# A change to a kernel

A Trainium2 kernel in Tile. Each change is traced through the code before it is run; then its result is given, and at the end why.

## The inputs

From the reference program:

~~~python
D_MODEL = 1024
BATCH = 1
SEQ = 256
DEPTH = 2
N_HEADS_A = 8
HEAD_DIM_A = 64
KV_LATENT = 256
IDX_HEADS = 8
IDX_DIM = 64
TOPK_MAX = 256
Q_BLOCK = 128
SSM_D_INNER = 1024
SSM_HEADS = 16
SSM_HEAD_DIM = SSM_D_INNER // SSM_HEADS
SSM_GROUPS = 2
SSM_STATE = 128
SSM_CONV = 4
SSM_CHUNK = 128
SC_WIDTH = D_MODEL
SC_CONV = 3
D_FF = -(-8 * D_MODEL // (3 * 256)) * 256
EPS = 1e-6
A_SIZES = (N_HEADS_A * HEAD_DIM_A, KV_LATENT, IDX_HEADS * IDX_DIM, IDX_DIM, IDX_HEADS)
B_SIZES = (SSM_D_INNER, SSM_D_INNER + 2 * SSM_GROUPS * SSM_STATE, SSM_HEADS)
D_IN_EVEN = sum(A_SIZES) + sum(B_SIZES)
D_OUT_EVEN = N_HEADS_A * HEAD_DIM_A + SSM_D_INNER
DEPTH_2 = 1
HEAD_DIM = 64
FOX_HEADS = 8
SWA_HEADS = 8
SWA_KV_HEADS = 2
SWA_GROUP = SWA_HEADS // SWA_KV_HEADS
WINDOW = 128
ROPE_THETA = 10000.0
N_GROUPS = 8
EXPERTS_PER_GROUP = 8
N_EXPERTS = N_GROUPS * EXPERTS_PER_GROUP
TOP_K = 2
D_EXPERT = D_MODEL // 2
MOE_BLOCK = 128
FOX_W = FOX_HEADS * HEAD_DIM
N_IN = sum(IN_SPLITS)
def setup_inputs(seed=0):
    out = dict(first_inputs(seed))
    for name, value in second_inputs(seed + 1).items():
        if name != "x":
            out[name + "_2"] = value
    return out
def setup_inputs(seed=0):
    import zlib
    import numpy as np
    out = dict(_drawn_inputs(seed))
    spreads = {}
    factors = {'l0_kv_norm': 5.283,
     'l1_ffn_norm': 3.944,
     'b_gate_2': 8.0,
     'attn_sinks_2': 5.156,
     'b_group_2': 8.0,
     'b_expert_2': 7.894,
     'l0_conv_b': 2.671,
     'l0_ssm_norm': 3.369}
    for name, (base, spread) in spreads.items():
        noise = np.random.default_rng([zlib.crc32(name.encode()), seed]).standard_normal(out[name].shape)
        drawn = base * np.exp(spread * noise) if base else spread * noise
        out[name] = __import__('jax').numpy.asarray(drawn.astype(out[name].dtype))
    for name, factor in factors.items():
        out[name] = (out[name] * factor).astype(out[name].dtype)
    return out
~~~

## The kernel

This version passes the check below. Parts that the changes do not touch are left out, as marked.

~~~python
from contextlib import ExitStack
import itertools
import numpy as np
import concourse.bass as bass
import concourse.tile as tile
from concourse import mybir
F32 = mybir.dt.float32
F32R = mybir.dt.float32r
BF16 = mybir.dt.bfloat16
I32 = mybir.dt.int32
AF = mybir.ActivationFunctionType
ALU = mybir.AluOpType
AX = mybir.AxisListType
PSUM = bass.MemoryType.PSUM
P = 128
T = 256
D = 1024
KT = D // P
# ... lines 19 to 25 left out
NE = 64
# ... lines 27 to 30 left out
NLATE1 = 10
NSLOT = 11
HURRY = 40
NWARM = 20
# ... lines 35 to 44 stand in the diff
    ("tri", 128), ("ones", 128), ("invf", 32), ("part8", 3), ("head8", 8),
    ("g_ffn0", 8), ("g_c1", 8), ("c1w", 24), ("g_ffn1", 8), ("g_attn2", 8),
    ("g_final", 8), ("bgate", 16), ("bforget", 8), ("sinks", 8),
]
# ... lines 49 to 52 left out
def offsets(cols):
    at, o = {}, 0
    for n, w in cols:
# ... lines 56 to 64 left out
HALVES = (((0, 512), (512, 1024)),) * 2
QUARTERS = (0, 256), (512, 768), (256, 512), (768, 1024)
class Turn:
    units = HALVES
    def __init__(self, net, gain, head=None):
        self.net, self.gain = net, gain
        self.head = lambda: head and head(self)
        self.xh = net.xt.tile([P, KT, T], F32R, tag="xh", name="xh")
        self.xl = net.xt.tile([P, KT, T], F32R, tag="xl", name="xl")
        self.ss = net.sm.tile([P, 2], F32, tag="ss", name="ss")
    def part(self, b, cols):
        net, nc = self.net, self.net.nc
        k0, k1 = (c // P for c in cols)
        ps = net.flip(b, range(k0, k1))
        ks, dst, n = slice(k0, k1), slice(b * P, b * P + P), k1 - k0
        xg = net.xt.tile([P, 4, P], F32, tag="xg", name="xg", bufs=2)[:, :n]
        nc.vector.tensor_tensor(xg, ps, self.gain[:, ks, None].to_broadcast([P, n, P]), op=ALU.mult)
        nc.scalar.activation(self.xh[:, ks, dst], xg, AF.Copy)
        nc.vector.tensor_tensor(self.xl[:, ks, dst], xg, self.xh[:, ks, dst].bitcast(F32), op=ALU.subtract)
    def use(self, b, cols):
        pass
    def done(self, b):
        self.net.square(self.ss, b)
    def rstd(self):
        return self.net.rstd_of(self.net.sm, self.ss, 2, D, "rstd")
class FinalTurn(Turn):
    def __init__(self, net):
        super().__init__(net, net.gain2)
        self.ss2 = net.sm.tile([P, 2], F32, tag="ss", name="ss2")
# ... lines 94 to 96 left out
        self.net.nc.vector.tensor_tensor(x, x, self.net.fn, op=ALU.mult)
        self.net.square(self.ss2, b)
class Routing:
    units = HALVES[0], QUARTERS
    def head(self):
        pass
    def __init__(self, net):
        self.net, mp = net, net.moe
        self.wr = net.wr
# ... lines 106 to 122 stand in the diff
        net, nc = self.net, self.net.nc
        if not cols[0]:
            self.ps[b] = net.wk()
# ... lines 126 to 161 stand in the diff
        self.dbg = dbg or {}
        self.ringslot = None
    def dump(self, name, ap):
        if name in self.dbg:
            self.nc.sync.dma_start(self.dbg[name], ap)
    def c(self, name, a=0, b=None):
        cst, (o, w) = next((t, at[name]) for t, at in ((self.kept, KO), (self.cst, DO), (self.cst0, LO)) if name in at)
        return cst[:, o + a:o + (w if b is None else b)]
# ... lines 170 to 172 left out
    def chunk(self, src, n=1024):
# ... lines 174 to 180 left out
        hi = self.parts.tile([P, 1024], F32R, tag="whi", name="whi")
        lo = self.parts.tile([P, 1024], F32R, tag="wlo", name="wlo")
        nc.scalar.activation(hi[:, :n], raw[:, :n], AF.Copy)
        nc.vector.tensor_tensor(lo[:, :n], raw[:, :n], hi[:, :n].bitcast(F32), op=ALU.subtract)
        return hi, lo
    def mm3(self, ps, sh, sl, mh, ml, start, stop, **kw):
        mm = self.nc.tensor.matmul
        mm(ps, sh, mh, start=start, stop=False, **kw)
        mm(ps, sh, ml, start=False, stop=False, **kw)
        mm(ps, sl, mh, start=False, stop=stop, **kw)
    def acc(self):
        return self.psA.tile([P, 512], F32, tag="acc", name="acc")
    def wk(self):
        return self.psB.tile([P, 512], F32, tag="wk", name="wk")
    def btype(self, srcs, xh, xl, first=None, ps=None):
        ps = self.acc() if ps is None else ps
# ... lines 197 to 202 left out
    def rstd_of(self, pool, x, n, width, name):
        nc = self.nc
        r = pool.tile([P, n], F32, tag=name, name=name) if isinstance(name, str) else name
        nc.vector.tensor_scalar(r, x, 1.0 / width, EPS, op0=ALU.mult, op1=ALU.add)
        nc.gpsimd.tensor_tensor(r, r, self.mhalf[:, :n], op=ALU.pow)
        return r
    def row_of(self, cols, dst):
        n = len(cols)
        ps = self.wk()
        for i, col in enumerate(cols):
            self.nc.tensor.matmul(ps[:, i * P:(i + 1) * P], col.to_broadcast([P, P]), self.c("ident"),
                                  start=True, stop=True)
        self.nc.scalar.copy(dst, ps[:, :n * P])
    def out_chunk(self, src, accs, yh, yl, kt, first):
        hi, lo = self.chunk(src)
        for b in range(2):
            for half in range(2):
                sl = slice(half * 512, half * 512 + 512)
                self.mm3(accs[b][half], yh[:, kt, b * P:b * P + P], yl[:, kt, b * P:b * P + P],
                         hi[:, sl], lo[:, sl], first, False)
    def residual(self, accs, b, cols, scale=None):
        nc, (c0, c1) = self.nc, cols
# ... lines 225 to 229 left out
    def out_last(self, srcs, ys, accs, first, turn, scale=None, loaded=None):
        parts = [self.chunk(src) for src in srcs]
        if loaded:
            loaded()
        units = turn.units if turn else HALVES
        for b in range(2):
            for cols in units[b]:
                half, n, sl = cols[0] // 512, 0, slice(*cols)
                for (hi, lo), (yh, yl, kt) in zip(parts, ys):
                    self.mm3(accs[b][half][:, cols[0] - 512 * half:cols[1] - 512 * half],
                             yh[:, kt, b * P:b * P + P], yl[:, kt, b * P:b * P + P],
                             hi[:, sl], lo[:, sl], first and n == 0, n == len(ys) - 1,
                             skip_group_check=cols[0] % 512 > 0)
# ... lines 243 to 252 left out
        for cols in units[1]:
# ... lines 254 to 262 left out
        junk = self.xt.tile([P, D], BF16, tag="xg", name="junk", bufs=2)
        self.nc.scalar.activation(junk, self.x[:, b], AF.Square, accum_out=ss[:, b:b + 1])
    def flip(self, b, ks):
        ps = self.wk()
        for i, k in enumerate(ks):
            self.nc.tensor.transpose(ps[:, i * P:i * P + P], self.x[:, b, k * P:k * P + P], self.c("ident"))
        return ps[:, :P * len(ks)].rearrange("p (k t) -> p k t", t=P)
    def parts16(self, pool, ps, mask, n, name):
# ... lines 271 to 273 left out
        rest = pool.tile([3 * n, T], F32, name=name + "_r")
        nc.vector.tensor_copy(b[0], ps)
        nc.vector.tensor_tensor(rest, ps, b[0], op=ALU.subtract)
# ... lines 277 to 282 left out
    def rows(self, rstd):
        rb = self.sm.tile([P, T], F32, tag="rb", name="rb")
        self.row_of([rstd[:, 0:1], rstd[:, 1:2]], rb)
        return rb
# ... lines 287 to 289 left out
    def attend(self, pool, b, qT, kT, v, vcol, mask, oh, ol, bias=None, sinks=None):
# ... lines 291 to 307 left out
        def softmax(hs, rows, ps):
# ... lines 309 to 314 left out
            pt = pool.tile([P, 2, T], F32, tag="at_p", name="at_p", bufs=4)
# ... lines 316 to 326 left out
        def values(pairs):
            pTs = []
            for hs, rows, pt in pairs:
                tp = self.wk()
                for j in range(2):
                    for s in range(nb):
                        i = j * nb + s
                        nc.tensor.transpose(tp[:, i * P:i * P + P], pt[:, j, s * P:s * P + P], self.c("ident"))
                pT = pool.tile([P, 4, P], F32, tag="at_pT", name="at_pT", bufs=3)
                nc.scalar.copy(pT[:, :2 * nb].rearrange("p a t -> p (a t)"), tp[:, :2 * nb * P])
                pTs.append(pT)
            for j in range(2):
                for s in range(nb):
                    for (hs, rows, _), pT in zip(pairs, pTs):
                        h = hs[j]
                        nc.tensor.matmul(oT[rows, (h // 2) * P:(h // 2) * P + P], v[:, s, vcol(h):vcol(h) + 64],
                                         pT[:, j * nb + s], start=s == 0, stop=s == nb - 1)
        done = [scores(q4) for q4 in range(2)]
        oT = self.wk()
# ... lines 346 to 349 left out
        nc.scalar.activation(oh[:, :4, dst], o3, AF.Copy)
        nc.vector.tensor_tensor(ol[:, :4, dst], o3, oh[:, :4, dst].bitcast(F32), op=ALU.subtract)
    def begin(self, ctx, dense):
        tc = self.tc
        kp = ctx.enter_context(tc.tile_pool(name="kept", bufs=1))
        self.psB = ctx.enter_context(tc.tile_pool(name="psB", bufs=4, space=PSUM))
        self.kept = kp.tile([P, NKEPT], F32, name="kept")
        self.kept16 = kp.tile([P, NKEPT16], BF16, name="kept16")
        self.mhalf = kp.tile([P, 4], F32, name="mhalf")
# ... lines 359 to 365 stand in the diff
        self.m_swa = cp.tile([P, T], BF16, name="m_swa")
    def load_consts(self, op):
        nc, d = self.nc, self.d
        nc.sync.dma_start(self.cst, d["cst"])
# ... lines 370 to 372 left out
        nc.vector.tensor_scalar(self.negI, self.c("ident"), -BIG, None, op0=ALU.mult)
# ... lines 374 to 380 left out
    def layer0(self, turn):
        tc, nc, d = self.tc, self.nc, self.d
        with ExitStack() as ctx:
            op = ctx.enter_context(tc.tile_pool(name="l0", bufs=1))
            xh = self.xt.tile([P, KT, T], F32R, tag="xh", name="xh")
            xl = self.xt.tile([P, KT, T], F32R, tag="xl", name="xl")
# ... lines 387 to 391 left out
            nc.scalar.activation(warm, self.mhalf, AF.Copy)
            idle = op.tile([P, 256], BF16, name="idle")
            nc.vector.memset(idle, 0.0)
            self.busy(idle, NWARM, idle[:, :P])
            g0 = []
            for q in range(4):
                if q % 2 == 0:
                    xr = self.ring.tile([P, 1024], F32, tag="raw", name="xr")
                sl = slice(q % 2 * 512, q % 2 * 512 + 512)
# ... lines 401 to 412 left out
            ss = self.sm.tile([P, 2], F32, tag="ss", name="ss")
            self.square(ss, 0)
            junk = self.xt.tile([P, D], BF16, tag="xg", name="junk", bufs=2)
            nc.vector.scalar_tensor_tensor(junk, self.x[:, 1], 1.0, self.x[:, 1], op0=ALU.mult, op1=ALU.mult,
                                           accum_out=ss[:, 1:2])
            rstd = self.rstd_of(self.sm, ss, 2, D, "rstd")
# ... lines 419 to 432 left out
            with tc.tile_pool(name="dsa", bufs=1) as dp:
# ... lines 434 to 456 left out
                    junk = self.xt.tile([P, D], BF16, tag="xg", name="junk", bufs=2)
                    nc.scalar.activation(junk[:, :256], ckv[:, b], AF.Square, accum_out=ssk[:, b:b + 1])
                nc.vector.tensor_tensor(ikT, accs[2][:, :T], rb, op=ALU.mult)
                rk = self.rstd_of(self.sm, ssk, 2, 256, "rk")
# ... lines 461 to 551 left out
        ps = self.wk()
# ... lines 553 to 559 left out
        ps = self.wk()
# ... lines 561 to 611 left out
    def mamba(self, ctx, xs, zs, cb, dt, decays, yah, yal, turn):
        tc, nc, d, cv = self.tc, self.nc, self.d, self.cv
        mp = ctx.enter_context(tc.tile_pool(name="mam", bufs=1))
# ... lines 615 to 621 left out
                    nc.tensor.transpose(ps[:, i * P:i * P + P], xs[:, g * 4 + i, b * P:b * P + P], self.c("ident"))
# ... lines 623 to 628 left out
        ss = mp.tile([P, 4], F32, name="ssg")
# ... lines 630 to 661 left out
        def project(c0, uh, ul, k0, scale, turn=None):
# ... lines 663 to 678 left out
        nc.scalar.activation(e, t, AF.Exp, scale=-1.0)
# ... lines 680 to 701 left out
    def ffn(self, turn, w, nxt):
        tc, nc, d = self.tc, self.nc, self.d
        with tc.tile_pool(name="ffn", bufs=2) as fp:
            rstd = turn.rstd()
# ... lines 706 to 751 left out
            last = step(new)
# ... lines 753 to 756 left out
    def layer1(self, turn, nxt):
        tc, nc, d = self.tc, self.nc, self.d
        with tc.tile_pool(name="l1", bufs=2) as lp:
# ... lines 760 to 795 left out
    def angles(self, pool):
# ... lines 797 to 801 left out
        cs = self.cpool.tile([P, 2, 2, 32], F32, name="cs")
# ... lines 803 to 817 left out
        self.cs = cs
# ... lines 819 to 828 left out
    def mixer(self, turn):
        tc, nc, d = self.tc, self.nc, self.d
        gates_pool = tc.tile_pool(name="b2", bufs=1)
        with gates_pool as gp:
# ... lines 833 to 835 left out
            with tc.tile_pool(name="att2", bufs=1) as ap:
                xh, xl = turn.xh, turn.xl
                r1, ss = turn.rstd(), turn.ss2
# ... lines 839 to 888 left out
                        nc.tensor.transpose(tp[:, i * P:i * P + P], ro[:, i * P:i * P + P], self.c("ident"))
# ... lines 890 to 931 left out
            for i in range(2):
                for s in range(2):
                    if i == 0 and s == 1:
                        self.slot(NMID - 1, mid[NMID - 1])
                    for j in range(2):
# ... lines 937 to 939 left out
                        for m in range(2):
                            c0 = m * P
# ... lines 942 to 946 left out
                for j in range(2):
                    sl = slice(4 * i + 2 * j, 4 * i + 2 * j + 2)
                    g = gates[0][:, sl]
                    nc.vector.tensor_tensor(g, g, gates[1][:, sl], op=ALU.add)
                    nc.scalar.activation(mh[:, sl], g, AF.Copy)
                    nc.vector.tensor_tensor(ml[:, sl], g, mh[:, sl].bitcast(F32), op=ALU.subtract)
# ... lines 953 to 957 left out
        last = range(8 - NLAST, 8)
        self.out_last([d["b2_out"][c] for c in last], [(mh, ml, c) for c in last], accs, False, turn,
# ... lines 960 to 962 left out
    def slot(self, i, t=None):
# ... lines 964 to 967 left out
        parts = 4 if i == 3 * NE - 1 else 1
        n = 4096 // parts
        for c in range(parts):
            self.nc.sync.dma_start(t[:, c * n:c * n + n], self.d["wx"][e, w, :, c * n:c * n + n])
        self.pieces[i] = t
    def open_moe(self):
        self.moe = self.outer.enter_context(self.tc.tile_pool(name="moe", bufs=1, side="right", reuse_waits="tile"))
        self.wr = self.moe.tile([P, KT, 72], F32, name="wr")
        self.nc.sync.dma_start(self.wr, self.d["w_rout"])
# ... lines 977 to 989 stand in the diff
        for i in ids:
            self.slots[i] = pool
            tiles[i] = pool.tile([P, 4096], F32, tag=f"w{i}", name=f"w{i}")
# ... lines 993 to 1000 left out
    def route(self, rp, lg):
# ... lines 1002 to 1004 left out
        nc.vector.tensor_reduce(gm[:, :, 0], lg[:, :, :8], axis=AX.X, op=ALU.max)
        grp = self.take(rp, lg[:, :, :8], gm, "grp")
        t4 = rp.tile([P, 2, 8, 8], F32, name="t4")
        sel = rp.tile([P, 2, 8], F32, name="rsel")
        for b in range(2):
            nc.vector.scalar_tensor_tensor(t4[:, b], grp[:, b, :, None].to_broadcast([P, 8, 8]), TAKEN,
                                           lg[:, b, 8:].rearrange("p (g j) -> p g j", g=8),
                                           op0=ALU.is_equal, op1=ALU.mult)
        nc.vector.tensor_reduce(sel, t4.rearrange("p b g j -> p b j g"), axis=AX.X, op=ALU.add)
        top = rp.tile([P, 2, 8], F32, name="top")
        v12 = rp.tile([P, 2, 8], F32, name="v12")
        for b in range(2):
            nc.vector.max(top[:, b], sel[:, b])
        self.busy(self.x[:, 0, :256], 2, top.rearrange("p b j -> p (b j)"))
# ... lines 1019 to 1029 left out
        rk = rp.tile([P, 2, NE], F32, name="rk")
        ps = self.wk()
# ... lines 1032 to 1036 left out
        self.rk = rk
        self.dump("rk", rk)
        self.chosen = lg, gm, grp, sel, top, ex, og4, eb
    def gates(self, rp):
        nc = self.nc
        lg, gm, grp, sel, top, ex, og4, eb = self.chosen
# ... lines 1043 to 1053 left out
        rev = self.c("rev")
        for b in range(2):
            nc.vector.scalar_tensor_tensor(o1[:, b], sel[:, b], top[:, b, 0:1], rev, op0=ALU.is_equal, op1=ALU.mult)
        nc.vector.tensor_reduce(ix, o1, axis=AX.X, op=ALU.max)
# ... lines 1058 to 1073 left out
        gt = rp.tile([P, 2, NE], F32, name="gt")
# ... lines 1075 to 1078 left out
        self.gt = gt
        self.dump("gt", gt)
        ps = self.wk()
        for b in range(2):
            nc.tensor.matmul(ps[:NE, 0:1], eb[:, b], self.c16("ones", 0, 1), start=b == 0, stop=b == 1)
        thr = rp.tile([NE, 7], F32, name="thr")
        more = rp.tile([NE, 1], F32, name="more")
        more16 = rp.tile([NE, 1], BF16, name="more16")
        nc.vector.tensor_scalar(thr, self.c("iota4", 0, 7)[:NE], 32.0, None, op0=ALU.mult)
        nc.vector.tensor_scalar(thr, thr, ps[:NE, 0:1], 0.0, op0=ALU.is_lt, op1=ALU.add, accum_out=more)
        nc.vector.tensor_copy(more16, more)
        ps = self.wk()
        mb = more16.to_broadcast([NE, P])
        nc.tensor.matmul(ps[:, :NE], mb, self.c16("stri")[:NE, :NE], start=True, stop=True)
        nc.tensor.matmul(ps[:, NE:2 * NE], mb, self.c16("tri")[:NE, :NE], start=True, stop=True)
        self.ends = rp.tile([P, NE], F32, name="ends")
        nc.vector.tensor_copy(self.ends, ps[:, NE:2 * NE])
        key = rp.tile([P, 2, NE], F32, name="key")
        kv = rp.tile([P, 2, NE], F32, name="kv")
        nc.vector.scalar_tensor_tensor(key, ps[:, None, :NE].to_broadcast([P, 2, NE]), 32.0, self.rk,
                                       op0=ALU.mult, op1=ALU.add)
        nc.vector.tensor_scalar(kv, self.rk, 33.0, None, op0=ALU.is_ge)
        nc.vector.scalar_tensor_tensor(key, key, -32.0, kv, op0=ALU.add, op1=ALU.mult)
        for i in range(2):
            nc.vector.tensor_tensor(kv, key, es[i], op=ALU.mult)
            nc.vector.tensor_reduce(self.keys[:, i], kv, axis=AX.X, op=ALU.add)
        self.nmore = rp.tile([1, 1], I32, name="nmore")
        nc.vector.tensor_copy(self.nmore, self.ends[0:1, NE - 1:NE])
    def gather(self, dest, sel, n):
        nc = self.nc
        per = 512 // n
        for j0 in range(0, 8, per):
# ... lines 1111 to 1145 stand in the diff
        p5 = pt[:, :256].rearrange("p (f g n) -> p f g n", f=2, g=2)
        sl = pool.tile([P, 2, 64], F32, tag="sl", name="sl", bufs=2)
        nc.scalar.activation(sl, p5[:, :, 0], AF.Silu)
# ... lines 1149 to 1191 stand in the diff
                    nc.tensor.matmul(ps[32 * c:32 * c + 32, :256], xe[:, j, e % 4 * 32:e % 4 * 32 + 32],
                                     w13[j // 4][:, o:o + 256], start=j == 0, stop=j == 7,
                                     tile_position=(0, 32 * c))
        for e in range(NE):
            last = e == NE - 1
            if e % 4 == 0:
                xe = self.moe.tile([P, 8, P], F32, tag="xe", name="xe", bufs=2)
                if e:
                    gather(e, 4, xe)
                else:
                    gather(0, 1, xe[:, :, :32])
            if e not in h1:
                up(e)
            if e == 0:
# ... lines 1206 to 1216 stand in the diff
                self.busy(h.rearrange("p f n -> p (f n)"), 8)
            if last:
                self.finish(mp, h, w2, dg, fn)
                break
            ps = self.wk()
# ... lines 1222 to 1231 stand in the diff
            if e == NE // 2 - 1:
                self.further(mp)
            if e == NE - 3:
                s = (3 * NE - NSLOT) % NSLOT
                fn = self.slots[s].tile([P, 4096], F32, tag=f"w{s}", name="fn2")[:, :D]
                for half in range(2):
                    g = self.c("g_fin2", 4 * half, 4 * half + 4)
                    self.row_of([g[:, k:k + 1] for k in range(4)], fn[:, half * 512:half * 512 + 512])
    def busy(self, rhs, n, lhs=None):
        lhs = self.c("ident") if lhs is None else lhs
        ps = self.wk()[:lhs.shape[-1], :rhs.shape[-1]]
        for _ in range(n):
            self.nc.tensor.matmul(ps, lhs, rhs, start=True, stop=True)
    def down(self, ps, h, w2, k, c):
        o = c * 1024 + k * 256
        self.nc.tensor.matmul(ps[32 * c:32 * c + 32, :256], h[:, k % 2, (k // 2) * 32:(k // 2) * 32 + 32],
                              w2[:, o:o + 256], start=k == 0, stop=k == 3, tile_position=(0, 32 * c))
    def further(self, mp):
# ... lines 1250 to 1254 left out
        with tc.If(n > 0), tc.For_i(0, n, 1):
            ne = mp.tile([1, NE], F32, name="ne")
# ... lines 1257 to 1259 left out
            nc.vector.tensor_copy(ei, ef)
            r = nc.sync.value_load(ei[0:1, 0:1], min_val=0, max_val=NE - 1)
            io = mp.tile([P, P], F32, name="io")
            c32 = mp.tile([P, 1], F32, name="c32")
# ... lines 1264 to 1282 stand in the diff
                    w = mp.tile([P, 512], F32, tag="mw", name="mw")
                    src = d["wx"][bass.ds(r, 1), j // 4].rearrange("e p n -> p (e n)")
                    o = i * 2048 + j % 4 * 512
                    nc.sync.dma_start(w, src[:, o:o + 512])
# ... lines 1287 to 1293 stand in the diff
                for i in range(2):
                    w = mp.tile([P, 512], F32, tag="mw", name="mw")
                    nc.sync.dma_start(w.rearrange("p (c n) -> p c n", c=2), src[:, 2 * i:2 * i + 2, k])
                    for c in (2 * i, 2 * i + 1):
                        nc.tensor.matmul(ps[32 * c:32 * c + 32, :256],
# ... lines 1299 to 1305 stand in the diff
        nc = self.nc
        fn = fn.rearrange("p (c n) -> p c n", c=4)
# ... lines 1308 to 1314 stand in the diff
            ps = self.wk()
            for k in range(4):
                for c in range(c0, c1):
                    self.down(ps, h, w2, k, c)
            nc.vector.tensor_copy(y[32 * c0:32 * c1], ps[32 * c0:32 * c1, :256])
        def add(c0, c1):
            self.combine(y, dT, range(c0, c1), True)
            for c in range(c0, c1):
                for b in range(2):
                    junk = mp.tile([P, 256], BF16, tag="junkf", name="junkf", bufs=2)
                    nc.scalar.activation(junk, res[c][b], AF.Square, accum_out=ss[:, b, c:c + 1])
                if c < 3:
                    for b in range(2):
                        nc.vector.tensor_tensor(os[b][:, c], res[c][b], fn[:, c], op=ALU.mult)
# ... lines 1329 to 1332 left out
        nc.vector.tensor_reduce(s2, ss, axis=AX.X, op=ALU.add)
        r = self.rstd_of(mp, s2, 2, D, "rf")
        def scale(b, c0, c1):
            o = os[b][:, c0:c1]
            if b:
                nc.scalar.activation(o, o, AF.Copy, scale=r[:, 1:2])
            else:
                nc.vector.tensor_scalar(o, o, r[:, 0:1], None, op0=ALU.mult)
        for c0 in (0, 2):
            for b in range(2):
                if c0:
                    scale(b, 2, 3)
# ... lines 1345 to 1348 left out
                nc.sync.dma_start(self.out[b * P:b * P + P, 256 * c0:256 * c0 + 512], os[b][:, c0:c0 + 2].rearrange("p c n -> p (c n)"))
def build(tc, d, out, dbg=None):
    net = Net(tc, d, out, dbg)
    with ExitStack() as ctx:
        net.outer = ctx
        with ExitStack() as dense:
            net.begin(ctx, dense)
            net.xt = dense.enter_context(tc.tile_pool(name="xt", bufs=1))
            with ExitStack() as bufs2:
                net.xt = bufs2.enter_context(tc.tile_pool(name="xt", bufs=1))
                with ExitStack() as accs:
                    net.psA = accs.enter_context(tc.tile_pool(name="psA", bufs=4, space=PSUM))
                    with ExitStack() as bufs:
                        net.ring = bufs.enter_context(tc.tile_pool(name="ring", bufs=6))
                        net.parts = bufs.enter_context(tc.tile_pool(name="parts", bufs=6))
# ... lines 1364 to 1371 left out
                    net.parts = bufs2.enter_context(tc.tile_pool(name="parts2", bufs=3, reuse_waits="tile"))
                    net.open_slots("early", range(NEARLY))
                    net.ringslot = net.open_slots("ringslot", [NRING], False)[NRING]
                    net.turns = itertools.cycle(range(4))
                    rt = net.mixer(turn)
                psR = ctx.enter_context(tc.tile_pool(name="psR", bufs=1, space=PSUM))
                net.res = [psR.tile([P, 512], F32, name=f"res{c}") for c in range(4)]
# ... lines 1379 to 1389 stand in the diff
                                        net.x[:, :, 256 * c:256 * c + 256], start=True, stop=False,
                                        skip_group_check=True)
        net.open_slots("late", range(NLATE1, NSLOT))
        net.moe2 = ctx.enter_context(tc.tile_pool(name="moe2", bufs=1, side="right", reuse_waits="tile"))
        net.experts()
def b_tiles(w):
    n = w.shape[1] // P
    return np.ascontiguousarray(w.reshape(KT, P, n, P).transpose(2, 1, 0, 3).reshape(n, P, 1024))
def a_tiles(w, m=512):
    n = w.shape[1] // m
    return np.ascontiguousarray(w.reshape(4, 2, P, n, m).transpose(3, 0, 2, 1, 4).reshape(4 * n, P, 2 * m))
def o_tiles(w):
    return np.ascontiguousarray(w.reshape(-1, P, 1024))
def kcols(g):
    return g.reshape(-1, P).T
def rep(v):
    return np.broadcast_to(v.reshape(1, -1), (P, v.size))
def layouts(i):
    f = np.float32
    d = {}
    d["x"] = np.ascontiguousarray(i["x"].reshape(2, P, D).transpose(1, 0, 2))
    d["xT"] = np.ascontiguousarray(i["x"].reshape(T, KT, P).transpose(2, 1, 0).reshape(P, KT * T))
# ... lines 1412 to 1415 left out
    cst = {
        "ident": np.eye(P, dtype=f), "tri": (k <= l).astype(f), "stri": (k < l).astype(f),
# ... lines 1418 to 1421 left out
        "rev": rep(np.arange(8, 0, -1, dtype=f)), "iota4": rep(np.tile(np.arange(1, 33, dtype=f), 4)),
        "g_fin2": kcols(i["final_norm_2"]), "invf": rep(f(10000.0) ** (-half * f(2.0) / f(64))),
        "kvn": kcols(i["l0_kv_norm"]),
        "convw": i["l0_conv_w"].reshape(4, 12, P).transpose(2, 1, 0).reshape(P, 48),
        "convb": kcols(i["l0_conv_b"]), "ssmn": kcols(i["l0_ssm_norm"]),
        "dch": kcols(np.repeat(i["l0_D"], 64)),
        "g_ffn0": kcols(i["l0_ffn_norm"]), "g_c1": kcols(i["l1_conv_norm"]),
# ... lines 1429 to 1435 stand in the diff
        "sinks": rep(i["attn_sinks_2"][0]),
        "brout": np.concatenate([rep(i["b_group_2"][0]), rep(i["b_expert_2"][0])], 1),
    }
    for name, cols in (("kept", KEPT_COLS), ("cst", DENSE_COLS), ("cst0", L0_COLS)):
        d[name] = np.ascontiguousarray(np.concatenate([cst[n].reshape(P, w) for n, w in cols], 1), dtype=f)
    d["g_attn0"] = np.ascontiguousarray(kcols(i["l0_attn_norm"]))
# ... lines 1442 to 1446 left out
    d["w_ukv"] = np.ascontiguousarray(np.stack(
        [i["l0_w_uk"].transpose(2, 0, 1).reshape(2, P, 512), i["l0_w_uv"].transpose(1, 0, 2).reshape(2, P, 512)]
    ).transpose(2, 0, 1, 3).reshape(P, 2048))
    d["l0_out"] = o_tiles(i["l0_out_w"])
    for n in ("l0", "l1"):
        gu = np.concatenate([i[n + "_w_gate"].reshape(D, NSTEP, 256), i[n + "_w_up"].reshape(D, NSTEP, 256)], 2)
        d[n + "_gu"], d[n + "_gu_b"] = a_tiles(gu[:, 0]), b_tiles(gu[:, 1:].reshape(D, -1))
# ... lines 1454 to 1457 left out
    d["pos"] = np.ascontiguousarray(i["positions_2"].reshape(2, P).T)
# ... lines 1459 to 1464 left out
    d["b2_proj"] = np.concatenate(
        [np.ascontiguousarray(i[n][0].reshape(4, P, 4, 256).transpose(2, 1, 0, 3).reshape(4, P, 1024))
         for n in ("w_proj_fox_2", "w_proj_swa_2")], 0)
    d["b2_out"] = o_tiles(i["w_out_2"][0])
    wr = np.concatenate([i["w_group_2"][0], i["w_expert_2"][0]], 1)
    d["w_rout"] = np.ascontiguousarray(wr.reshape(KT, P, 72).transpose(1, 0, 2))
# ... lines 1471 to 1477 stand in the diff
def kernel(**inputs):
    import concourse.bacc as bacc
    from concourse.bass_utils import run_bass_kernel_spmd
    arrays = layouts({n: np.asarray(a) for n, a in inputs.items()})
# ... lines 1482 to 1484 left out
    out = nc.dram_tensor("out_y", (T, D), F32, kind="ExternalOutput").ap()
# ... lines 1486 to 1488 left out
    return r.results[0]["out_y"].reshape(1, T, D)
~~~

## The check

Each version is built for the chip and then run in the instruction-level simulator with its race detector on. The run must end, and the outputs must be finite and agree with the reference within bounds. A version can fail by a data race, a semaphore race, a deadlock, NaN or inf, wrong values, a read of memory that it has not written, or a refusal by the build. The simulator fills memory that was never written with NaN and refuses most reads of bytes that still belong to an earlier tile. Tile gives a tile its slot at its first write; tiles of one tag take their slots in the order in which the code first writes them, while other ready work may be reordered; a deadlock over slots is found when the kernel is built. The race detector takes semaphore waits and drains, with what follows from them, as order. Queue order serves between TensorE's matmuls and transposes, except in the row-tile case below; on another engine it does not order a compute instruction's write after an earlier compute instruction's read, whatever the distance. It also counts as data races, when nothing orders them, two engines on one PSUM bank and 32-partition quadrant, reads included; two matmuls from different row tiles of one tiling mode into one bank and quadrant; and two Pool instructions in which different Q7 cores both read or both write the same 16 partitions, the cores being counted from each operand's start partition. A wait on an engine's compute instruction covers its earlier compute instructions. Most reads of SBUF or PSUM bytes last written under another tensor's name are refused, padding included.

## Change 1, to the kernel above

~~~diff
--- before.py
+++ after.py
@@ -35,10 +35,11 @@
 ORDER = "c4 c5 b0 b1 c6 a0 c7 c8 a1 c9 d0 d1 z0 z1 z2 z3"
 DBANK = "wk"
 NLAST = 3
+WIDE = range(4, NE - 2)
 MAGIC = 1.5 * 2.0 ** 23
 TWO_PI = (6.28125, 0.0019350051879882812, 2 * np.pi - 6.28125 - 0.0019350051879882812)
 KEPT_COLS = [
-    ("ident", 128), ("iota4", 128), ("rev", 8), ("g_ffn2", 8), ("g_moe", 8), ("g_fin2", 8), ("brout", 72),
+    ("ident", 128), ("iota4", 128), ("rev", 8), ("g_ffn2", 8), ("g_fin2", 8), ("brout", 72),
 ]
 KEPT16 = [("tri", 128), ("stri", 128), ("ones", 128)]
 DENSE_COLS = [
@@ -106,17 +107,17 @@
         net.nc.vector.tensor_tensor(self.wr, self.wr, net.c("g_ffn2")[:, :, None].to_broadcast([P, KT, 72]),
                                     op=ALU.mult)
         net.keys = mp.tile([P, 2, 2], F32, name="keys")
-        self.rstd = mp.tile([P, 2], F32, name="rstd3")
+        net.rstd3 = mp.tile([P, 2], F32, name="rstd3")
         self.ss = mp.tile([P, 2], F32, name="ss3")
         self.lg = mp.tile([P, 2, 72], F32, name="lg")
         self.xT = [mp.tile([P, KT, P], F32, tag="xe", name="xT3", bufs=2) for _ in range(2)]
-        self.ps, self.rest = {}, {}
+        self.ps = {}
     def part(self, b, cols):
         net, nc = self.net, self.net.nc
         k0, k1 = (c // P for c in cols)
         ps = net.flip(b, range(k0, k1))
         if b:
-            self.flipped = nc.vector.tensor_copy(self.xT[b][:, k0:k1], ps)
+            nc.vector.tensor_copy(self.xT[b][:, k0:k1], ps)
         else:
             nc.scalar.copy(self.xT[b][:, k0:k1], ps)
     def use(self, b, cols):
@@ -126,36 +127,12 @@
         for k in range(cols[0] // P, cols[1] // P):
             self.last = nc.tensor.matmul(self.ps[b][:, :72], self.xT[b][:, k], self.wr[:, k],
                                          start=k == 0, stop=k == KT - 1)
-        if not b:
-            self.rows(0, cols)
-            self.rows2(0, cols)
     def done(self, b):
         net, nc = self.net, self.net.nc
         net.square(self.ss, b)
-        rstd = net.rstd_of(net.moe, self.ss[:, b:b + 1], 1, D, self.rstd[:, b:b + 1])
-        if b:
-            with net.tc.issue_after(self.flipped.ins):
-                for cols in self.units[1]:
-                    self.rows(1, cols)
+        rstd = net.rstd_of(net.moe, self.ss[:, b:b + 1], 1, D, net.rstd3[:, b:b + 1])
         nc.vector.scalar_tensor_tensor(self.lg[:, b], self.ps[b][:, :72], rstd, net.c("brout"),
                                        op0=ALU.mult, op1=ALU.add)
-    def rows(self, b, cols):
-        net, nc = self.net, self.net.nc
-        c0, c1 = cols
-        x = net.x[:, b, c0:c1].rearrange("p (q j) -> p j q", j=8)
-        if b:
-            rest = self.xT[0][:, c0 // P:c1 // P].rearrange("p k t -> p (k t)")
-        else:
-            rest = net.xt.tile([P, 512], F32, tag="xg", name="rest", bufs=2)
-        rest = self.rest[b, cols] = rest.rearrange("p (j q) -> p j q", j=8)
-        g = net.xg[b][0][:, :, c0 // 8:c1 // 8]
-        nc.scalar.activation(g, x, AF.Copy)
-        nc.vector.tensor_tensor(rest, x, g, op=ALU.subtract)
-    def rows2(self, b, cols):
-        nc, rest = self.net.nc, self.rest[b, cols]
-        g = [t[:, :, cols[0] // 8:cols[1] // 8] for t in self.net.xg[b]]
-        nc.scalar.activation(g[1], rest, AF.Copy)
-        nc.vector.tensor_tensor(g[2], rest, g[1], op=ALU.subtract)
 class Net:
     def __init__(self, tc, d, out, dbg=None):
         self.tc, self.nc, self.d, self.out = tc, tc.nc, d, out
@@ -359,7 +336,7 @@
         cp = dense.enter_context(tc.tile_pool(name="const", bufs=1))
         self.cpool = cp
         self.sm = dense.enter_context(tc.tile_pool(name="small", bufs=2))
-        self.x = cp.tile([P, 2, D], F32, name="x")
+        self.x = kp.tile([P, 2, D], F32, name="x")
         self.cst = cp.tile([P, NDENSE], F32, name="cst")
         self.negI = cp.tile([P, P], BF16, name="negI")
         self.m_causal = cp.tile([P, T], BF16, name="m_causal")
@@ -977,13 +954,6 @@
     def late_slots(self):
         self.open_slots("mid2", range(NMID, NRING))
         self.slot(NRING, self.ringslot)
-        self.rows0 = self.outer.enter_context(
-            self.tc.tile_pool(name="rows0", bufs=1, side="right", reuse_waits="tile"))
-        self.xg = {}
-        self.row_tiles(self.rows0, 0, range(3))
-        self.row_tiles(self.rows0, 1, range(1))
-    def row_tiles(self, pool, b, parts):
-        self.xg.setdefault(b, []).extend(pool.tile([P, 8, P], BF16, name=f"xg{b}{i}") for i in parts)
     def open_slots(self, name, ids, now=True):
         pool = self.outer.enter_context(self.tc.tile_pool(name=name, bufs=1, side="right", reuse_waits="tile"))
         tiles = {}
@@ -1111,35 +1081,15 @@
             ps = self.wk()
             for j in range(j0, min(8, j0 + per)):
                 for b in range(2):
-                    for i in range(3):
-                        nc.tensor.matmul(ps[:, (j - j0) * n:(j - j0) * n + n], self.xg[b][i][:, j], sel[:, b],
-                                         start=b + i == 0, stop=b + i == 3)
+                    nc.tensor.matmul(ps[:, (j - j0) * n:(j - j0) * n + n], self.x[:, b, j * P:j * P + P], sel[:, b],
+                                     start=b == 0, stop=b == 1)
             m = min(8, j0 + per) - j0
             nc.vector.tensor_tensor(dest[:, j0:j0 + m], ps[:, :m * n].rearrange("p (j n) -> p j n", j=m),
-                                    self.c("g_moe", j0, j0 + m)[:, :, None].to_broadcast([P, m, n]), op=ALU.mult)
-    def split_rstd(self, pool, rstd):
+                                    self.c("g_ffn2", j0, j0 + m)[:, :, None].to_broadcast([P, m, n]), op=ALU.mult)
+    def activate(self, pool, ps):
         nc = self.nc
-        self.rs3 = pool.tile([P, 2, 3], BF16, name="rs3")
-        rest = pool.tile([P, 2], F32, name="rs_rest")
-        nc.vector.tensor_copy(self.rs3[:, :, 0], rstd)
-        nc.vector.tensor_tensor(rest, rstd, self.rs3[:, :, 0], op=ALU.subtract)
-        nc.vector.tensor_copy(self.rs3[:, :, 1], rest)
-        nc.vector.tensor_tensor(self.rs3[:, :, 2], rest, self.rs3[:, :, 1], op=ALU.subtract)
-    def factors(self, sel, n):
-        nc = self.nc
-        ps = self.wk()
-        for e in range(n):
-            for b in range(2):
-                for c in range(4):
-                    nc.tensor.matmul(ps[32 * c:32 * c + 32, 3 * e:3 * e + 3], sel[:, b, 32 * e:32 * e + 32],
-                                     self.rs3[:, b], start=b == 0, stop=b == 1, tile_position=(0, 32 * c))
-        rs = self.moe2.tile([P, 4], F32, tag="rs", name="rs", bufs=3)[:, :n]
-        nc.vector.tensor_reduce(rs, ps[:, :3 * n].rearrange("p (e i) -> p e i", i=3), axis=AX.X, op=ALU.add)
-        return rs
-    def activate(self, pool, ps, rs):
-        nc = self.nc
-        a = pool.tile([P, 256], F32, tag="a", name="a", bufs=2)
-        nc.scalar.activation(a, ps[:, :256], AF.Copy, scale=rs)
+        a = pool.tile([P, 512], F32, tag="a", name="a", bufs=1)[:, :256]
+        nc.scalar.copy(a, ps[:, :256])
         pt = self.wk()
         for hf in range(2):
             nc.tensor.transpose(pt[:, hf * P:hf * P + P], a[:, hf * P:hf * P + P], self.c("ident"))
@@ -1149,43 +1099,65 @@
         h = pool.tile([P, 2, 64], F32, tag="h", name="h", bufs=2)
         nc.vector.tensor_tensor(h, p5[:, :, 1], sl, op=ALU.mult)
         return h
+    def activate2(self, pool, ps):
+        nc = self.nc
+        a = pool.tile([P, 512], F32, tag="a", name="a", bufs=1)[:64]
+        nc.scalar.copy(a, ps[:64])
+        pt = self.wk()
+        for k in range(4):
+            nc.tensor.transpose(pt[:, k * 64:k * 64 + 64], a[:, k * P:k * P + P], self.c("ident")[:64, :64])
+        p4 = pt[:, :256].rearrange("p (c f g n) -> p g f c n", c=2, f=2, g=2)
+        sl = pool.tile([P, 2, 64], F32, tag="sl", name="sl", bufs=2)
+        h = pool.tile([P, 2, 64], F32, tag="h", name="h", bufs=2)
+        s4, h4 = (t.rearrange("p f (c n) -> p f c n", c=2) for t in (sl, h))
+        nc.scalar.activation(s4, p4[:, 0], AF.Silu)
+        nc.vector.tensor_tensor(h4, p4[:, 1], s4, op=ALU.mult)
+        return h
     def spread(self, pool, dg):
         nc = self.nc
         ps = self.wk()
         for b in range(2):
             nc.tensor.transpose(ps[:, b * P:b * P + P], dg[:, b], self.c("ident"))
-        dT = pool.tile([P, T], F32, tag="dT", name="dT", bufs=2)
+        dT = pool.tile([P, T], F32, tag="dT", name="dT", bufs=1)
         nc.scalar.copy(dT, ps[:, :T])
         return dT
-    def combine(self, y, dT, cs=range(4), last=False, busy=0):
+    def combine(self, y, dT, cs=range(4), last=False):
         nc = self.nc
         for b in range(2):
             for c in cs:
                 r = slice(32 * c, 32 * c + 32)
                 nc.tensor.matmul(self.res[c][:, b * 256:b * 256 + 256], dT[r, b * P:b * P + P], y[r], start=False,
                                  stop=last and b == 1, tile_position=(32 * c, 0), skip_group_check=True)
-                if busy and c % 2:
-                    self.busy(y, busy)
-    def sel(self, e, n):
-        sel = self.moe2.tile([P, 2, P], BF16, tag="sel", name="sel", bufs=2)[:, :, :32 * n]
-        i32 = self.c("iota4", 0, 32)
-        for b in range(2):
-            self.nc.vector.tensor_tensor(sel[:, b].rearrange("p (e s) -> p e s", e=n),
-                                         i32[:, None, :].to_broadcast([P, n, 32]),
-                                         self.rk[:, b, e:e + n, None].to_broadcast([P, n, 32]), op=ALU.is_equal)
-        return sel
+    def combine4(self, y4, dT):
+        for c in range(4):
+            for b in range(2):
+                self.nc.tensor.matmul(self.res[c][:, b * 256:b * 256 + 256], dT[:, b * P:b * P + P],
+                                      y4[:, c * 256:c * 256 + 256], start=False, stop=False, skip_group_check=True)
+    def picks(self, dest, e, n, factor):
+        for b in range(2):
+            for i in range(n):
+                self.nc.vector.tensor_scalar(dest[:, b, 32 * i:32 * i + 32], self.c("iota4", 0, 32),
+                                             self.rk[:, b, e + i:e + i + 1], factor(b, e + i),
+                                             op0=ALU.is_equal, op1=ALU.mult)
     def experts(self):
         tc, nc, d = self.tc, self.nc, self.d
         mp = self.moe2
-        rs, h1 = {}, {}
+        h1 = {}
         def gather(e, n, xe):
-            sel = self.sel(e, n)
+            sel = mp.tile([P, 2, P], F32, tag="sel", name="sel", bufs=1)[:, :, :32 * n]
+            self.picks(sel, e, n, lambda b, e: self.rstd3[:, b:b + 1])
             self.gather(xe, sel, 32 * n)
-            f = self.factors(sel, n)
-            rs.update({e + i: f[:, i:i + 1] for i in range(n)})
         def up(e):
             h1[e] = ps = self.wk()
             w13 = [self.pieces.pop(3 * e + w) for w in range(2)]
+            if e in WIDE:
+                for j in range(8):
+                    for c in range(2):
+                        o = c * 2048 + (j % 4) * 512
+                        nc.tensor.matmul(ps[32 * c:32 * c + 32], xe[:, j, e % 4 * 32:e % 4 * 32 + 32],
+                                         w13[j // 4][:, o:o + 512], start=j == 0, stop=j == 7,
+                                         tile_position=(0, 32 * c))
+                return
             for j in range(8):
                 for c in range(4):
                     o = (c // 2) * 2048 + (j % 4) * 512 + (c % 2) * 256
@@ -1206,11 +1178,21 @@
                 gather(1, 3, xe[:, :, 32:])
                 self.gates(self.rt)
             w2 = self.pieces.pop(3 * e + 2)
-            dg = mp.tile([P, 2, P], F32, tag="dg", name="dg", bufs=2)
-            for b in range(2):
-                nc.vector.tensor_scalar(dg[:, b], self.c("iota4"), self.rk[:, b, e:e + 1], self.gt[:, b, e:e + 1],
-                                        op0=ALU.is_equal, op1=ALU.mult)
-            h = self.activate(mp, h1[e], rs[e])
+            if e % 4 == 0:
+                n = min(4, NE - 1 - e)
+                dg = mp.tile([P, 2, P], F32, tag="dg", name="dg", bufs=1)
+                if n < 4:
+                    nc.vector.memset(dg, 0.0)
+                self.picks(dg, e, n, lambda b, e: self.gt[:, b, e:e + 1])
+                y4 = mp.tile([P, D], F32, tag="y4", name="y4", bufs=1)
+                if n < 4:
+                    nc.vector.memset(y4[32 * n:], 0.0)
+            if last:
+                dg = mp.tile([P, 2, P], F32, tag="dg", name="dg", bufs=1)
+                for b in range(2):
+                    nc.vector.tensor_scalar(dg[:, b], self.c("iota4"), self.rk[:, b, e:e + 1],
+                                            self.gt[:, b, e:e + 1], op0=ALU.is_equal, op1=ALU.mult)
+            h = (self.activate2 if e in WIDE else self.activate)(mp, h1[e])
             if e == 0:
                 up(1)
             if e == NE - 2:
@@ -1222,10 +1204,11 @@
             for k in range(4):
                 for c in range(4):
                     self.down(ps, h, w2, k, c)
-            y = mp.tile([P, 256], F32, tag="y", name="y", bufs=2)
-            nc.vector.tensor_copy(y, ps[:, :256])
-            dT = self.spread(mp, dg)
-            self.combine(y, dT, busy=e == NE - 2)
+            for c in range(4):
+                copy = nc.vector.tensor_copy if c % 2 else nc.scalar.copy
+                copy(y4[32 * (e % 4):32 * (e % 4) + 32, 256 * c:256 * c + 256], ps[32 * c:32 * c + 32, :256])
+            if e % 4 == 3 or e == NE - 2:
+                self.combine4(y4, self.spread(mp, dg))
             for i2 in range(3 * e, 3 * e + 3):
                 if i2 + NSLOT < 3 * NE:
                     self.slot(i2 + NSLOT)
@@ -1264,19 +1247,19 @@
             nc.vector.tensor_scalar(c32, ci, 32.0, None, op0=ALU.mult)
             nc.vector.tensor_scalar(io, self.c("iota4"), c32, None, op0=ALU.add)
             nc.vector.tensor_scalar(ci, ci, 1.0, None, op0=ALU.add)
-            sel = mp.tile([P, 2, 32], BF16, name="msel")
-            dg = mp.tile([P, 2, P], F32, tag="dg", name="mdg", bufs=2)
+            sel = mp.tile([P, 2, 32], F32, name="msel")
+            dg = mp.tile([P, 2, P], F32, name="mdg")
             tt = mp.tile([P, P], F32, name="mtt")
             for b in range(2):
                 k1, k2 = (self.keys[:, i, b:b + 1] for i in range(2))
                 nc.vector.tensor_scalar(sel[:, b], io[:, :32], k1, None, op0=ALU.is_equal)
                 nc.vector.scalar_tensor_tensor(sel[:, b], io[:, :32], k2, sel[:, b], op0=ALU.is_equal, op1=ALU.add)
+                nc.vector.tensor_scalar(sel[:, b], sel[:, b], self.rstd3[:, b:b + 1], None, op0=ALU.mult)
                 nc.vector.tensor_scalar(dg[:, b], io, k1, self.pr[:, 0, b:b + 1], op0=ALU.is_equal, op1=ALU.mult)
                 nc.vector.tensor_scalar(tt, io, k2, self.pr[:, 1, b:b + 1], op0=ALU.is_equal, op1=ALU.mult)
                 nc.vector.tensor_tensor(dg[:, b], dg[:, b], tt, op=ALU.add)
             xe = mp.tile([P, 8, 32], F32, name="mxe")
             self.gather(xe, sel, 32)
-            rs = self.factors(sel, 1)
             ps = self.wk()
             for j in range(8):
                 for i in range(2):
@@ -1287,7 +1270,7 @@
                     for c in (2 * i, 2 * i + 1):
                         nc.tensor.matmul(ps[32 * c:32 * c + 32, :256], xe[:, j], w[:, c % 2 * 256:c % 2 * 256 + 256],
                                          start=j == 0, stop=j == 7, tile_position=(0, 32 * c))
-            h = self.activate(mp, ps, rs)
+            h = self.activate(mp, ps)
             ps = self.wk()
             for k in range(4):
                 src = d["wx"][bass.ds(r, 1), 2].rearrange("e p (c k n) -> p (e c) k n", c=4, k=4)
@@ -1299,7 +1282,7 @@
                                          h[:, k % 2, (k // 2) * 32:(k // 2) * 32 + 32],
                                          w[:, c % 2 * 256:c % 2 * 256 + 256], start=k == 0, stop=k == 3,
                                          tile_position=(0, 32 * c))
-            y = mp.tile([P, 256], F32, tag="y", name="y", bufs=2)
+            y = mp.tile([P, D], F32, tag="y4", name="y", bufs=1)[:, :256]
             nc.vector.tensor_copy(y, ps[:, :256])
             self.combine(y, self.spread(mp, dg))
     def finish(self, mp, h, w2, dg, fn):
@@ -1308,7 +1291,7 @@
         os = [self.moe.tile([P, 4, 256], F32, tag="xe", name="o", bufs=2) for _ in range(2)]
         ss = mp.tile([P, 2, 4], F32, name="ssf")
         s2 = mp.tile([P, 2], F32, name="s2f")
-        y = mp.tile([P, 256], F32, tag="y", name="y", bufs=2)
+        y = mp.tile([P, D], F32, tag="y4", name="y", bufs=1)[:, :256]
         dT = self.spread(mp, dg)
         res = [[self.res[c][:, b * 256:b * 256 + 256] for b in range(2)] for c in range(4)]
         def down(c0, c1):
@@ -1379,11 +1362,6 @@
             net.open_slots("late1", range(NMID2, NLATE1))
             net.rt = ctx.enter_context(tc.tile_pool(name="rt", bufs=1, side="right", reuse_waits="tile"))
             net.route(net.rt, rt.lg)
-            net.row_tiles(net.rt, 1, range(1, 3))
-            with tc.issue_after(net.routed.ins):
-                for cols in rt.units[1]:
-                    rt.rows2(1, cols)
-                net.split_rstd(net.rt, rt.rstd)
             for c in range(4):
                 with tc.issue_after(net.ranked.ins if c == 3 else rt.last.ins):
                     tc.nc.tensor.matmul(net.res[c].rearrange("p (b n) -> p b n", b=2), net.c("ident"),
@@ -1429,7 +1407,7 @@
         "c1w": i["l1_conv_w"].reshape(3, 8, P).transpose(2, 1, 0).reshape(P, 24),
         "g_ffn1": kcols(i["l1_ffn_norm"]), "g_attn2": kcols(i["attn_norm_2"][0]),
         "g_final": kcols(i["final_norm"]), "bgate": kcols(i["b_gate_2"][0].reshape(-1)),
-        "g_ffn2": kcols(i["ffn_norm_2"][0]), "g_moe": i["ffn_norm_2"][0].reshape(P, 8),
+        "g_ffn2": kcols(i["ffn_norm_2"][0]),
         "part16": (r[:, None] // 16 == np.arange(3)).astype(f), "head16": (r[:, None] % 16 == np.arange(16)).astype(f),
         "part8": (r[:, None] // 8 == np.arange(3)).astype(f), "head8": -(r[:, None] % 8 == np.arange(8)).astype(f),
         "dtb": rep(i["l0_dt_bias"]), "alog": rep(i["l0_A_log"]), "bforget": rep(i["b_forget_2"][0]),
@@ -1471,7 +1449,7 @@
     wx = d["wx"] = np.empty((NE, 3, P, 4096), f)
     for w in range(2):
         for k, n in enumerate(("w1_2", "w3_2")):
-            rows = i[n][0].reshape(NE, P, 8, 512)[:, :, 4 * w:4 * w + 4]
+            rows = i[n][0].reshape(NE, 8, P, 512)[:, 4 * w:4 * w + 4].transpose(0, 2, 1, 3)
             wx[:, w, :, 2048 * k:2048 * k + 2048] = rows.reshape(NE, P, 2048)
     wx[:, 2] = i["w2_2"][0].reshape(NE, 4, P, 4, 256).transpose(0, 2, 3, 1, 4).reshape(NE, P, 4096)
     return d
~~~

### Trace

1. The hunks, in order.
- `WIDE = range(4, NE - 2)`: experts 4 to 61. `g_moe` leaves `KEPT_COLS`.
- `Routing`: `rstd3` moves to `net`; `rows`, `rows2` and `rest` go.
- `begin`: `x` moves from `cp` to `kp`.
- `late_slots`: `rows0` and the `xg` tiles go.
- `gather`: fp32 `x` slices against fp32 `sel`, gain `g_ffn2`; `split_rstd` and `factors` go.
- `activate`: tag `a` becomes [P, 512], `bufs=1`. `activate2` is new.
- `spread`: `dT` at `bufs=1`. `combine4` and `picks` are new.
- `experts`: `sel` fp32, `bufs=1`; wide `up`; `dg` and `y4` per four experts; four PSUM copies on two engines.
- `further`: `msel` fp32 times `rstd3`, `mdg` under its own tag, `y` under tag `y4`.
- `finish`: `y` under tag `y4`.
- `build`: row splits go.
- `layouts`: `g_moe` goes, `w1`/`w3` rows reordered.

2. Does the contraction order still agree? `gather` uses `self.x[:, b, j * P:j * P + P]` as stationary, so output partition p of chunk j is feature 128j + p. `g_ffn2` is `kcols`, giving [p, j] = g[128j + p]. The weights are `reshape(NE, 8, P, 512)[:, 4w:4w+4].transpose(0, 2, 1, 3)`, so piece w, partition p, block jj holds row 128(4w + jj) + p. All three agree. `start=b == 0, stop=b == 1` closes each column group before the next starts in that bank. `sel` carries `rstd3` of its token, and each slot column has one nonzero entry, so the scale dropped from `activate` is applied once. `further` multiplies `msel` the same way.

3. Are `x` and `rstd3` written before the reads? `x` keeps its name and now lives in `kept`, entered on `ctx`, which is open through `net.experts()`. `rstd3[:, b]` is written by `rstd_of` in `done(b)`, in pool `moe` on `outer`. Both outlive their readers.

4. Wide `up` and `activate2`, e = 4. For c = 0, `o = (j % 4) * 512` is `w1`; for c = 1, `o = 2048 + (j % 4) * 512` is `w3`, ending at 4096 for j = 3. Outputs are partitions 0 to 31 and 32 to 63, 512 fp32 each, one bank, different quadrants, so the two `start` flags clear separate bits. `a[:64]` copies `ps[:64]`, all written. Transpose k puts column 64k + 32g + n. With k = 2c + f this matches `"p (c f g n)"`. `h[p, f, 32c + n]` then holds hidden unit 128(2c + f) + p. The old `activate` gives `h[p, f, 32·c2 + n]` = unit 256·c2 + 128f + p, which is the same layout. The `Silu` read and the VectorE read of `pt` are ordered through `s4`.

5. Single-slot tags: is there a cycle? `sel`: `gather(0, 1)` matmuls free it before `gather(1, 3)` writes. `dg` for e = 0 is written at e = 0 and read by `spread` at e = 3, before the next `dg` at e = 4. `further` runs at e = 31 after `combine4` has read that group's `y4`, and `mdg` has its own tag. At e = 60, n = min(4, 3) = 3: `dg` is zeroed, `y4[96:]` is zeroed, experts 60, 61, 62 fill partitions 0 to 95, and `combine4` runs at e = 62. At e = 63 the new `dg` and `finish`'s `y` follow that read. No writer holds a slot its own reader still needs. `picks(dg, ...)` reads `self.gt` after `self.gates` at e = 0.

6. `combine4`. `dT` is the transpose of `dg[:, b]`: partition 32i + s is slot s of expert e + i, and `y4` partition 32(e % 4) + s matches. `y4` column block c is output columns 256c, the block of `res[c]`. The contraction spans 128 partitions, all written: four experts, or three plus the memset. Flags stay `start=False` on banks seeded by the identity matmul in `build`. These full-array matmuls meet the 32-row tiles of `combine` only in `further` and `finish`, a different tiling mode, so queue order serves.

7. The four copies. `copy(y4[32 * (e % 4):..., 256 * c:...], ps[32 * c:32 * c + 32, :256])`, ScalarE for c = 0, 2 and VectorE for c = 1, 3.
- e = 0: c = 0 moves partitions 0–31 to 0–31; c = 1 moves 32–63 to 0–31; c = 2 moves 64–95 to 0–31; c = 3 moves 96–127 to 0–31.
- e = 62: every destination is 64–95, columns up to 1024.
Is it a bank conflict? The engines read one bank, but quadrants 0, 2 against 1, 3, and the check counts only bank and quadrant together. The Trainium skill, page "PSUM — Partial Sum Buffer", states that different quadrants of one bank ran clean. Each read also waits on the `down` matmuls through the tile. The destinations are disjoint columns.
Is the partition shift legal? Every operand starts at 0, 32, 64 or 96 and spans 32. The Trainium skill, page "VectorE: DVE Perf Modes", tracks input and output start quadrants separately, and restricts start partitions only between SBUF inputs; each copy has one input, from PSUM. For ScalarE the Trainium skill does not say, so a refusal there remains possible but is not shown by any line.

8. Removed waits. The blocks under `issue_after(self.flipped.ins)` and `issue_after(net.routed.ins)` carried queue hints only, and the instructions in them are gone, with their data edges. No printed line still names `flipped`, `xg[...]`, `rs3` or `g_moe`. The call sites of `combine` pass no `busy`; lines 1329 to 1332 of `finish` are left out.

9. Space, bytes per partition in the expert phase. Removed: `rows0` 8192, two `xg` tiles 4096, `y` 2048, one `dg` 1024, one `dT` 1024, total 16384. Added: `x` 8192, `y4` 4096, `mdg` 1024, `msel` 128, total 13440. `sel` stays 1024 and `a` stays 2048. Before `late_slots`, `x` was already resident. The net is a decrease, though the full total cannot be formed. PSUM pools are unchanged.

10. Precision. The gather was exact through three bf16 parts; it is now an fp32 matmul with one nonzero term per column, followed by the gain. The expert matmuls consuming `xe` are fp32 as well, so the added error is a rounding or two per element. Routing logits do not depend on the gather.

11. Weighing. No certain fault was found: layouts agree (steps 2, 4, 6), every new read has a writer under its name, and the single-slot tags form no cycle. The riskiest new access is the pair of engines reading one `wk` bank with a partition shift; `ps[32 * c:32 * c + 32, :256]` closes the conflict by giving each engine its own quadrants. The remaining risks are a build refusal over the ScalarE shift or over pool placement. The forecast is a pass.

Verdict before the run: it passes the check (chance of passing: 66 in 100).

### Result

The version passed the check. It also gave the right result on a Trainium2 chip.

## Why change 1 passed

A near version read memory that it had not written, or went out of bounds:

~~~text
RuntimeError: Attempt to read data for sbuf tensor y4_13552 (id: 1652) accessed memory that's potentially conflicting with
  - y4_13280 (line 1187, 
~~~

From that version to this one:

~~~diff
--- before.py
+++ after.py
@@ -1186,4 +1186,6 @@
                 self.picks(dg, e, n, lambda b, e: self.gt[:, b, e:e + 1])
                 y4 = mp.tile([P, D], F32, tag="y4", name="y4", bufs=1)
+                if n < 4:
+                    nc.vector.memset(y4[32 * n:], 0.0)
             if last:
                 dg = mp.tile([P, 2, P], F32, tag="dg", name="dg", bufs=1)
~~~

The weakest place is the last group of experts. At e = 60, `n = min(4, NE - 1 - e)` is 3. The copies into `y4[32 * (e % 4):32 * (e % 4) + 32, ...]` for experts 60, 61 and 62 therefore fill partitions 0 to 95 only, and expert 63 goes to `finish`. At e = 62, `combine4` reads `y4[:, c * 256:c * 256 + 256]` over all 128 partitions. Tag `y4` has `bufs=1`, so without a further write partitions 96 to 127 still hold expert 59's rows, written under the previous tile.

The deciding rule comes from the check and the message: most reads of bytes that still belong to an earlier tile are refused, and this matmul's read of `y4` is one of them. The near version's message fits this. `y4_13552` is likely the tile of e = 60, and `y4_13280` is likely that of e = 56.

`nc.vector.memset(y4[32 * n:], 0.0)` writes partitions 96 to 127 under the new tile, across all 1024 columns, and the copies cover the rest. The old `y` needed no such line, because one copy wrote all its 128 partitions.

`nc.vector.memset(dg, 0.0)` zeroes the matching rows of `dT`, so finite stale rows would likely add zero on a chip; that case was not run.

The trace in hindsight. Steps 5 and 6 decided it: "three plus the memset" closes the read that the near version failed on. Step 11 ranked the PSUM copies as riskier than this read.

Step 2's "each slot column has one nonzero entry" and step 10's "one nonzero term per column" are false. The right value is at most one: 512 picks over 2048 slots leave at least 1536 columns zero. The conclusion stands. Step 9's listed items do sum to 16384 and 13440, but its list of removals misses the small `rs`, `rs3`, `rs_rest` and `g_moe`, which only widen the decrease.

Steps 2 and 8 rested on left-out lines, in `route` and `finish`. The build, the check and the chip run settle step 7's ScalarE partition shift and step 9's space doubt.

To carry over. When a change batches several iterations into one tile of a reused slot, run the last, short group by hand. Check that every partition the batched matmul reads is written under the new tile, even where the other operand is zero.
